# A change to a kernel

A Trainium2 kernel in raw Bass. Each change is traced through the code before it is run; then its result is given, and at the end why.

## The inputs

From the reference program:

~~~python
D_MODEL = 1024
BATCH = 1
SEQ = 512
DEPTH = 2
GRID_W = 64
CTX_LEN = 256
HEAD_DIM = 128
A_Q_HEADS = 4
A_KV_HEADS = 2
B_Q_HEADS = 4
B_KV_HEADS = 2
A_GROUP = A_Q_HEADS // A_KV_HEADS
B_GROUP = B_Q_HEADS // B_KV_HEADS
A_QW = A_Q_HEADS * HEAD_DIM
A_KVW = A_KV_HEADS * HEAD_DIM
B_QW = B_Q_HEADS * HEAD_DIM
B_KVW = B_KV_HEADS * HEAD_DIM
ATTN_SECTIONS = (A_QW, A_KVW, A_KVW, B_QW, B_KVW, B_KVW)
ATTN_IN = A_QW + 2 * A_KVW + B_QW + 2 * B_KVW
ATTN_MIX = A_QW + B_QW
ATTN_SCALE = HEAD_DIM ** -0.5
Q_BLOCK = 128
WINDOW = 128
ROPE_THETA = 10000.0
ROPE_AXIS_DIM = HEAD_DIM // 2
GLA_HEADS = 4
GLA_KEY_DIM = D_MODEL // 2
GLA_VAL_DIM = D_MODEL
GLA_DK = GLA_KEY_DIM // GLA_HEADS
GLA_DV = GLA_VAL_DIM // GLA_HEADS
GLA_IN = 2 * GLA_KEY_DIM + 2 * GLA_VAL_DIM
GLA_GATE_RANK = 16
GLA_GATE_NORM = 16.0
GLA_CHUNK = 64
D_FF = 2816
CONV_W = 3
N_ATTN_LAYERS = (DEPTH + 1) // 2
N_GLA_LAYERS = DEPTH // 2
DEEPNORM_ALPHA = (2 * DEPTH) ** 0.25
EPS = 1e-6
def setup_inputs(seed: int = 0) -> dict:
    key = jax.random.key(seed)
    ks = jax.random.split(key, 23)
    def nrm(k, shape, scale):
        return jax.random.normal(k, shape, jnp.float32) * scale
    d, f = D_MODEL, D_FF
    na, ng = N_ATTN_LAYERS, N_GLA_LAYERS
    return {
        'x': nrm(ks[0], (BATCH, SEQ, d), 1.0),
        'c': nrm(ks[1], (BATCH, d), 1.0),
        'ctx': nrm(ks[2], (BATCH, CTX_LEN, d), 1.0),
        'c_ctx': nrm(ks[3], (d,), 1.0),
        'ada_w': nrm(ks[4], (DEPTH, d, 6 * d), 0.5 * d ** -0.5),
        'ada_b': nrm(ks[5], (DEPTH, 6 * d), 0.01),
        'ln_g': 1.0 + nrm(ks[6], (DEPTH, 2, d), 0.02),
        'ln_b': nrm(ks[7], (DEPTH, 2, d), 0.02),
        'ffn_w_up': nrm(ks[8], (DEPTH, d, 2 * f), d ** -0.5),
        'ffn_conv_w': nrm(ks[9], (DEPTH, CONV_W, 2 * f), CONV_W ** -0.5),
        'ffn_conv_b': nrm(ks[10], (DEPTH, 2 * f), 0.01),
        'ffn_w_down': nrm(ks[11], (DEPTH, f, d), DEEPNORM_BETA * f ** -0.5),
        'attn_w_in': nrm(ks[12], (na, d, ATTN_IN), d ** -0.5),
        'attn_q_norm': 1.0 + nrm(ks[13], (na, HEAD_DIM), 0.02),
        'attn_k_norm': 1.0 + nrm(ks[14], (na, HEAD_DIM), 0.02),
        'attn_sink': nrm(ks[15], (na, B_Q_HEADS), 0.5),
        'attn_w_out': nrm(ks[16], (na, ATTN_MIX, d), DEEPNORM_BETA * ATTN_MIX ** -0.5),
        'gla_w_in': nrm(ks[17], (ng, d, GLA_IN), d ** -0.5),
        'gla_w_a1': nrm(ks[18], (ng, 2, d, GLA_GATE_RANK), d ** -0.5),
        'gla_w_a2': nrm(ks[19], (ng, 2, GLA_GATE_RANK, GLA_KEY_DIM), GLA_GATE_RANK ** -0.5),
        'gla_b_a': 1.0 + nrm(ks[20], (ng, 2, GLA_KEY_DIM), 0.5),
        'gla_head_norm': 1.0 + nrm(ks[21], (ng, GLA_DV), 0.02),
        'gla_w_out': nrm(ks[22], (ng, GLA_VAL_DIM, d), DEEPNORM_BETA * GLA_VAL_DIM ** -0.5),
    }
def setup_inputs(seed=0):
    import zlib
    import numpy as np
    out = dict(_drawn_inputs(seed))
    spreads = {}
    factors = {'ctx': 4.134,
     'c_ctx': 3.07,
     'ada_b': 8.0,
     'ffn_conv_b': 25.443,
     'attn_q_norm': 8.0,
     'attn_k_norm': 8.0,
     'attn_sink': 64.0,
     'gla_w_a1': 3.751,
     'gla_w_a2': 3.864,
     'gla_b_a': 3.005,
     'gla_head_norm': 46.752}
    for name, (base, spread) in spreads.items():
        noise = np.random.default_rng([zlib.crc32(name.encode()), seed]).standard_normal(out[name].shape)
        drawn = base * np.exp(spread * noise) if base else spread * noise
        out[name] = jnp.asarray(drawn.astype(out[name].dtype))
    for name, factor in factors.items():
        out[name] = (out[name] * factor).astype(out[name].dtype)
    return out
~~~

## The kernel

This version passes the check below. Parts that the changes do not touch are left out, as marked.

~~~python
from contextlib import ExitStack, nullcontext
import concourse.bass as bass
from concourse import mybir
FP32 = mybir.dt.float32
FP32R = mybir.dt.float32r
ALU = mybir.AluOpType
ACT = mybir.ActivationFunctionType
AX = mybir.AxisListType
P = 128
D_MODEL = 1024
KT = D_MODEL // P
LAT = 512
CTX = 256
TOK = LAT + CTX
GRID_W = 64
HEAD_DIM = 128
# ... lines 17 to 20 left out
FT = D_FF // P
FF_GROUPS = (8, 8, 6)
CONV_W = 3
GLA_HEADS = 4
GLA_RANK = 16
GLA_CHUNK = 128
GLA_LEVELS = 7
# ... lines 28 to 34 left out
N_ATTN_IN = 16
S_ATTN_OUT = N_ATTN_IN
# ... lines 37 to 45 stand in the diff
ADA_TILES = 48
SH1, SC1, G1, SH2, SC2, G2 = range(0, ADA_TILES, KT)
PAIR_AFTER = (3, 4, 6, 7, 9, 10, 12, 13, 14)
FIRST_PAIRS = [(first + 2 * m) // 2 for m in range(KT // 2) for first in (SH1, SC1)]
# ... lines 50 to 52 left out
VEC = {}
# ... lines 54 to 60 left out
        self.engine, self.sem, self.n, self.extra = engine, sem, 0, 0
# ... lines 62 to 72 left out
def trunk(nc, x_in, vec_in, rep_in, slabs_in, first_in, ada_in, rope_in, band_in, eye_in, a2_in, level_in, out):
    ctx = ExitStack()
    with ctx:
# ... lines 76 to 86 left out
        x_hi = place("x_hi", [KT, TOK], FP32R)
        x_lo = place("x_lo", [KT, TOK], FP32R)
# ... lines 89 to 91 left out
        raw_at = top[0]
# ... lines 93 to 114 left out
        def scratch(at, *shapes, dtype=FP32):
            got = []
            for name, shape in shapes:
                size = 4
                for n in shape:
                    size *= n
                got.append(nc.alloc_sbuf_tensor_at(name, [P, *shape], dtype, offset=at))
                at += (size + 31) // 32 * 32
            assert at <= nc.sbuf_usable_end, (shapes, at, nc.sbuf_usable_end)
            return got, at
# ... lines 125 to 136 left out
        [junk_f], _ = scratch(free_at + 7 * 4 * TOK, ("junk_f", [KT * P]))
        [gla_v, cum], _ = scratch(hid_at, ("gla_v", [TOK // P, 8 * P]), ("cum", [2, GLA_HEADS, TOK]))
        [a2, restart], _ = scratch(ada_at, ("a2", [2, GLA_HEADS * P]), ("restart", [TOK]))
        [gla_g], _ = scratch(ada_at, ("gla_g", [KT, LAT]))
        [gla_k, gla_q], gla_at = scratch(free_at, ("gla_k", [GLA_HEADS, TOK]), ("gla_q", [GLA_HEADS, LAT]))
        [soft], _ = scratch(gla_at, ("soft", [2, TOK]))
# ... lines 143 to 160 stand in the diff
                 "hid_ready", "act_seq", "dve_seq", "pool_seq", "out_done", "ssq_done", "squared", "normed",
                 "roped", "rope_p", "v_turned", "v_copied", "score_done", "shift_done", "exp_done",
# ... lines 163 to 169 stand in the diff
                 "var_done", "std2", "less_mean", "mean_done", "rms_done", "spread", "r_done", "squared_h",
                 "added", "sink_done", "key_r"]
        sem = {n: ctx.enter_context(nc.semaphore(n)) for n in names}
# ... lines 173 to 185 left out
        def square(h):
            return square_a[:, h % 3, :]
# ... lines 188 to 194 stand in the diff
            return h_res[:, 4 * z + c, LAT:TOK]
        def ada_bank(tile):
            return pm[2 + tile % 4 // 2][:, 512 * (tile % 2):512 * (tile % 2) + 2]
        def spread_r(a, b):
            return pm[2][:, a:b]
        def spread_m(a, b):
# ... lines 201 to 208 stand in the diff
            m = 1 << b
            v = (cum[:, z, h, 0:LAT] if src is None else src).rearrange("p (n t) -> p n t", t=2 * m)
            mid = m - 1 if z == 0 else m
            return v[:, :, 0:m], v[:, :, m:2 * m], v[:, :, mid:mid + 1].to_broadcast([P, LAT // (2 * m), m])
        def chunks(v):
            return v.rearrange("p (n t) -> p n t", t=GLA_CHUNK)
        @block.sync
        def _(sp):
# ... lines 217 to 297 left out
            sp.wait_ge(sem["gram_done"], LEVELS * GLA_HEADS)
# ... lines 299 to 309 left out
        def _(pe):
            def slab(base, i, u, hi, lo, tokens, tiles=KT, ready=None, value=0):
                s = base + u + i * 4
                slot, out_p = (base + u) % 2, pm[(base + u) % 2]
                pe.wait_ge(sem["split_lo"], s + 1)
                if not (isinstance(s, int) and s < 2):
                    pe.wait_ge(sem["psum_free"], s - 1)
                for k in range(tiles):
                    if ready is not None:
                        pe.wait_ge(ready, value + k + 1)
                    ks = slice(k * P, (k + 1) * P)
                    for w, x in ((w_hi, hi), (w_hi, lo), (w_lo, hi)):
                        for a, b in HALVES if tokens == TOK else HALVES[:1]:
                            last = pe.matmul(out_p[:, a:b], w[slot][:, ks], x[:, k, a:b],
                                             start=(k == 0 and w is w_hi and x is hi),
                                             stop=(k == tiles - 1 and w is w_lo))
                last.then_inc(sem["slab_done"], 1)
# ... lines 327 to 333 left out
                            pe.wait_ge(sem["psum_free"], base)
# ... lines 335 to 398 left out
            pe.wait_ge(sem["psum_free"], N_ATTN_IN)
# ... lines 400 to 479 left out
                pe.wait_ge(sem["psum_free"], s - 1)
# ... lines 481 to 484 left out
                pe.wait_ge(sem["psum_free"], s)
# ... lines 486 to 509 left out
            def logits(j):
                z, h = j // GLA_HEADS, j % GLA_HEADS
                if j == 0:
                    pe.wait_ge(sem["low_done"], 1)
                    pe.wait_ge(sem["a2_in"], 16)
                    pe.wait_ge(sem["h_ready"], 2 * KT)
                if j >= 2:
                    pe.wait_ge(sem["ld_done"], j - 1)
                for a, b in HALVES:
                    last = pe.matmul(pm[2 + j % 2][:, a:b], a2[0:2 * GLA_RANK, z, h * P:(h + 1) * P],
# ... lines 520 to 547 stand in the diff
                pe.wait_ge(sem["k_done"], q + 1)
                if q >= 1:
                    pe.wait_ge(sem["k_copied"], q)
                for j, c in enumerate(SCAN[q % 2]):
                    last = pe.transpose(pm[2][:, j * P:(j + 1) * P], k_out[:, c * P:(c + 1) * P], eye[:, :])
                last.then_inc(sem["k_turned"], 1)
            def chunk_states(q):
                h = q // 2
                pe.wait_ge(sem["k_copied"], q + 1)
                if q >= 1:
                    pe.wait_ge(sem["s_done"], 5 * q)
                if h >= 1:
                    pe.wait_ge(sem["o_scaled"], 2 * h)
                for j, c in enumerate(SCAN[q % 2]):
                    last = pe.matmul(state_sum(j), k_tok[:, j, :], gla_v[:, c, 2 * h * P:2 * (h + 1) * P],
                                     start=True, stop=True)
                last.then_inc(sem["s_prod"], 1)
            def gram(h, lv):
                n = LEVELS * h + lv
# ... lines 567 to 580 stand in the diff
                    pe.wait_ge(sem["level_used"], LEVELS * (h + 1))
                    pe.wait_ge(sem["q_done"], h + 1)
                    pe.wait_ge(sem["s_done"], 10 * (h + 1))
                for piece in pieces:
                    vt = piece // 2
                    v0 = (2 * h + vt) * P
                    for c in (2 * (piece % 2), 2 * (piece % 2) + 1):
                        dst = pm[3][:, 512 * vt + c * P:512 * vt + (c + 1) * P]
                        cs = slice(c * P, (c + 1) * P)
# ... lines 590 to 592 left out
                if 3 in pieces:
                    last.then_inc(sem["o_done"], 1)
            def head_sums(h):
                pe.wait_ge(sem["o_sq"], 2 * (h + 1))
                for t in range(LAT // P):
                    for vt in range(2):
                        last = pe.matmul(pm[1][:, 512 + t:513 + t], o_buf[:, vt, t * P:(t + 1) * P], ones[:, 0:1],
                                         start=(vt == 0), stop=(vt == 1))
                last.then_inc(sem["o_ssq"], 1)
# ... lines 602 to 605 left out
                last.then_inc(sem["o_spread"], 1)
# ... lines 607 to 625 stand in the diff
                if k == 3:
                    head_sums(GLA_HEADS - 1)
                if k == 6:
                    head_spread(GLA_HEADS - 1)
            first_slabs(S_GLA_OUT, o_hi2, o_lo2, LAT, [(k, sem["o_ready"], k + 1) for k in range(KT)],
# ... lines 631 to 637 left out
        def _(act):
            order = Order(act, sem["act_seq"])
            def split(s, slot):
                act.wait_ge(raw_in[slot % 4], 16 * (s // 4 + 1) if isinstance(s, int) else s)
                act.activation(w_hi[slot % 2][:, :], raw[slot % 4][:, :], ACT.Copy).then_inc(sem["split_hi"], 1)
            def step(base, i, u, evacuate, first=False):
                s = base + u + 4 * i
                act.wait_ge(sem["slab_done"], s + 1)
                if first:
                    evacuate(s, i, u, pm[(base + u) % 2])
                nxt = base + u + 2
                if not (isinstance(s, int) and s + 2 >= N_SLABS):
                    act.wait_ge(raw_in[nxt % 4], 16 * (nxt // 4 + 1) + 16 * i)
                    act.activation(w_hi[nxt % 2][:, :], raw[nxt % 4][:, :], ACT.Copy).then_inc(sem["split_hi"], 1)
                if not first:
                    evacuate(s, i, u, pm[(base + u) % 2])
# ... lines 654 to 661 left out
            def modulate(n, first, tokens, scale, shift):
                act.wait_ge(sem["x_ready"], first + n - 3)
                for c, (a, b) in enumerate(HALVES if tokens == TOK else HALVES[:1]):
                    last = act.activation(mod_t[:, n % 4, a:b], h_res[:, n, a:b], ACT.Identity,
                                          bias=shift[:, n, c:c + 1], scale=scale[:, n, c:c + 1])
# ... lines 667 to 670 left out
            for n in range(KT):
# ... lines 672 to 675 left out
                for c, (a, b) in enumerate(HALVES):
                    last = act.activation(mod_t[:, n % 4, a:b], h_res[:, n, a:b], ACT.Identity,
                                          bias=mods[:, 0, SH1 + n, c:c + 1], scale=mods[:, 0, SC1 + n, c:c + 1])
# ... lines 679 to 681 left out
                act.activation(qkv[:, s, :], src[:, 0:TOK], ACT.Copy).then_inc(sem["psum_free"], 1)
# ... lines 683 to 734 left out
                    last.then_inc(sem["psum_free"], 1)
# ... lines 736 to 749 left out
            def norm_phase(c, tokens):
# ... lines 751 to 753 left out
                if c == 3:
                    for n in range(KT):
                        act.wait_ge(sem["centred"], KT * c + n + 1)
                        act.activation(h_res[:, n, 0:tokens], h_res[:, n, 0:tokens], ACT.Identity, bias=col("ln_b", KT * c + n),
                                       scale=col("ln_g", KT * c + n)).then_inc(sem["h_ready"], 1)
# ... lines 759 to 767 left out
            def ffn(base, layer, tokens):
                s0 = base
                done = FT * layer
                for g, tiles in enumerate(FF_GROUPS):
                    with act.Fori(0, tiles // 2) as i:
                        for u in range(4):
                            def evacuate(s, i, u, src):
                                j = sum(FF_GROUPS[:g]) + 2 * i + u // 2
                                tile = j + FT * (u % 2)
                                pair = done + 2 * i + u // 2
                                acc = (acc_g, acc_v)[u % 2]
                                act.wait_ge(sem["acc_free"], pair + 1)
                                act.activation(acc[:, 0:tokens], src[:, 0:tokens], ACT.Identity,
                                               bias=vec[:, bass.ds(VEC["conv_b"] + 2 * FT * layer + tile, 1)],
                                               scale=vec[:, bass.ds(VEC["conv_w"] + 2 * FT * (CONV_W * layer + 1) + tile, 1)]
                                               ).then_inc(sem["lin_done"], 1)
                                if u % 2 == 1:
                                    act.wait_ge(sem["psum_free"], s)
                                    act.activation(acc_g[:, 0:tokens], acc_g[:, 0:tokens], ACT.Silu).then_inc(
                                        sem["silu_done"], 1)
                                    act.wait_ge(sem["acc_free"], pair + 2)
                                    act.activation(hid_hi[:, bass.ds(2 * i + u // 2, 1), 0:tokens],
                                                   hid_f[:, 0:tokens].rearrange("p (a b) -> p a b", a=1), ACT.Copy).then_inc(sem["hid_split"], 1)
# ... lines 791 to 797 left out
            def take_low(s, i, u, src):
                act.activation(low[0:2 * GLA_RANK, :], src[0:2 * GLA_RANK, 0:TOK], ACT.Copy).then_inc(sem["psum_free"], 1)
                act.wait_ge(sem["psum_free"], s + 1)
                act.sem_inc(sem["low_done"], 1)
            def take_key(s, i, u, src):
                act.activation(gla_k[:, u - 1, :], src[:, 0:TOK], ACT.Copy).then_inc(sem["psum_free"], 1)
            def softplus(h):
                both_ways = (2 * h, 2 * h + 1)
                for j in both_ways:
                    act.wait_ge(sem["logit_done"], j + 1)
                    if j >= 2:
                        act.wait_ge(sem["ld_done"], j - 1)
                    act.activation(soft[:, j % 2, :], pm[2 + j % 2][:, 0:TOK], ACT.Abs, bias=col("b_a", j)).then_inc(
                        sem["abs_done"], 1)
                for j in both_ways:
                    act.wait_ge(sem["abs_done"], j + 1)
                    order.mark(act.activation(soft[:, j % 2, :], soft[:, j % 2, :], ACT.Exp, scale=-1.0))
# ... lines 815 to 824 stand in the diff
                    act.wait_ge(sem["v_turned"], TOK // P + u - 1 + 4 * i)
                    act.activation(v_turn[:, u % 2, :], src[:, 0:TOK], ACT.Copy).then_inc(sem["psum_free"], 1)
                def copy_value(u):
                    act.wait_ge(sem["v_turned"], TOK // P + u + 1 + 4 * i)
                    act.activation(gla_v[:, :, bass.ds(4 * P * i + u * P, P)],
# ... lines 830 to 863 stand in the diff
                    act.wait_ge(sem["split_lo"], S_GLA_OUT)
                else:
                    act.wait_ge(sem["s_prod"], q)
# ... lines 867 to 875 stand in the diff
                if h >= 1:
                    act.wait_ge(sem["level_used"], n)
                if h >= 2:
                    act.wait_ge(sem["o_done"], h - 1)
                act.activation(pairs[:, h % 2, :], level_bank(n), ACT.Copy, scale=2.0).then_inc(sem["level_used"], 1)
            def square_output(h):
                act.wait_ge(sem["o_done"], h + 1)
                if h >= 1:
                    act.wait_ge(sem["o_ready"], 2 * h)
                for vt in range(2):
                    act.activation(o_buf[:, vt, :], pm[3][:, 512 * vt:512 * (vt + 1)], ACT.Square).then_inc(sem["o_sq"], 1)
            def output_std(h):
                act.wait_ge(sem["o_ssq"], h + 1)
                act.activation(small[:, 2, 0:4], pm[1][:, 512:516], ACT.Sqrt, bias=col("eps"), scale=1.0 / (2 * P)).then_inc(
                    sem["o_std"], 1)
            def copy_rms(h):
                act.wait_ge(sem["o_spread"], h + 1)
                if h >= 1:
                    act.wait_ge(sem["o_scaled"], 2 * h)
                act.activation(o_r[:, :], pm[1][:, 512:1024], ACT.Copy).then_inc(sem["o_r_copied"], 1)
            def finish_head(h):
                for vt in range(2):
                    act.wait_ge(sem["o_gated"], 2 * h + vt + 1)
# ... lines 899 to 922 stand in the diff
                if h >= 1:
                    finish_head(h - 1)
            square_output(GLA_HEADS - 1)
            output_std(GLA_HEADS - 1)
            copy_rms(GLA_HEADS - 1)
            finish_head(GLA_HEADS - 1)
# ... lines 929 to 933 left out
        def _(dve):
            order = Order(dve, sem["dve_seq"])
            def rest(s, nxt, i=0):
                dve.wait_ge(sem["split_hi"], s + 1)
                dve.tensor_tensor(w_lo[nxt % 2][:, :], raw[nxt % 4][:, :], w_hi[nxt % 2][:, :].bitcast(FP32),
                                  ALU.subtract).then_inc(sem["split_lo"], 1)
            def step(base, i, u, evacuate=None, first=False):
                s = base + u + 4 * i
                if first:
                    evacuate(s, i, u, pm[(base + u) % 2])
                if not (isinstance(s, int) and s + 2 >= N_SLABS):
                    rest(s + 2, base + u + 2)
                if evacuate is not None and not first:
                    evacuate(s, i, u, pm[(base + u) % 2])
# ... lines 948 to 960 left out
            def take_pair(tile, src):
                got = mods[:, :, :, :].rearrange("p l n c -> p (l n) c")[:, bass.ds(tile, 2), :]
                bias = col("ada_b", tile, 2).unsqueeze(2).to_broadcast([P, 2, 2])
# ... lines 964 to 1009 left out
                dve.wait_ge(sem["psum_free"], h + 1)
# ... lines 1011 to 1102 left out
                    dve.wait_ge(sem["psum_free"], s + 1)
# ... lines 1104 to 1209 left out
                                last.then_inc(sem["psum_free"], 1)
                                if u % 2 == 1:
                                    dve.wait_ge(sem["psum_free"], s + 1)
# ... lines 1213 to 1236 left out
            def decays(j):
                z, h = j // GLA_HEADS, j % GLA_HEADS
                dve.wait_ge(sem["abs_done"], j + 1)
                if j >= 1:
                    dve.wait_ge(sem["ld_done"], j)
                order.mark(dve.tensor_scalar(clipped[:, :], pm[2 + j % 2][:, 0:TOK], col("b_a", j), 0.0, ALU.add, ALU.min))
                order.wait()
                dve.wait_ge(sem["log_done"], j + 1)
                order.mark(dve.tensor_tensor(clipped[:, :], clipped[:, :], soft[:, j % 2, :], ALU.subtract))
                order.wait()
                order.mark(dve.tensor_tensor_scan(cum[:, z, h, :], restart[:, :], clipped[:, :], 0.0, ALU.mult, ALU.add))
                order.wait()
                last = dve.tensor_copy(chunk_sum[:, z, h, :].unsqueeze(2), chunks(cum[:, z, h, :])[:, :, P - 1:P])
                if z == 1:
                    order.mark(last)
                    order.wait()
# ... lines 1253 to 1291 stand in the diff
                if h >= 1:
                    dve.wait_ge(sem["o_done"], h)
                for j in range(5):
                    n = 5 * q + j
                    dst, src = state(z, STATE[z][j]), state_sum(j)
                    if j == 0:
                        dve.tensor_copy(dst, src).then_inc(sem["s_done"], 1)
                    else:
                        dve.wait_ge(sem["s_done"], n)
# ... lines 1301 to 1311 stand in the diff
            def scale_output(h):
                dve.wait_ge(sem["o_r_copied"], h + 1)
                for vt in range(2):
                    dve.scalar_tensor_tensor(o_buf[:, vt, :], pm[3][:, 512 * vt:512 * (vt + 1)], col("head_norm", vt),
                                             o_r[:, :], ALU.mult, ALU.mult).then_inc(sem["o_scaled"], 1)
            def output_low(h):
                for vt in range(2):
# ... lines 1319 to 1345 stand in the diff
            output_rms(GLA_HEADS - 1)
            scale_output(GLA_HEADS - 1)
            output_low(GLA_HEADS - 1)
            fuse(2)
            residual_phase(S_GLA_OUT, LAT, ALPHA, norm=2)
# ... lines 1351 to 1354 left out
        def _(pool):
            order = Order(pool, sem["pool_seq"])
            def low_part(first, tokens):
                for n in range(KT):
                    pool.wait_ge(sem["x_hi_done"], first + n + 1)
                    pool.tensor_tensor(x_lo[:, n, 0:tokens], mod_t[:, n % 4, 0:tokens], x_hi[:, n, 0:tokens].bitcast(FP32),
                                       ALU.subtract).then_inc(sem["x_ready"], 1)
            for s in range(N_ATTN_IN):
                if s < 6:
                    pool.wait_ge(sem["psum_free"], s + 1)
                    if s >= 3:
                        pool.wait_ge(sem["ssq_done"], s - 2)
                    pool.tensor_tensor(square(s), qkv[:, s, :], qkv[:, s, :], ALU.mult).then_inc(sem["squared"], 1)
# ... lines 1368 to 1379 left out
            sums_phase(1, TOK)
            low_part(2 * KT, TOK)
# ... lines 1382 to 1388 stand in the diff
                    last = pool.tensor_tensor(q_in[z][:, :], q_in[z][:, :], gla_q[:, h, :], ALU.mult)
                last.then_inc(sem["q_done"], 1)
            def gate_output(h):
                for vt in range(2):
                    pool.wait_ge(sem["o_scaled"], 2 * h + vt + 1)
                    pool.tensor_tensor(o_buf[:, vt, :], o_buf[:, vt, :], gla_g[:, 2 * h + vt, :], ALU.mult).then_inc(
# ... lines 1395 to 1418 stand in the diff
            pool.wait_ge(sem["o_ready"], KT)
# ... lines 1420 to 1423 left out
def _units():
    heads = [("b", h) for h in range(N_HEADS)] + [("a", h) for h in range(N_HEADS)]
    for group, h in heads:
        kv = h // (N_HEADS // N_KV)
        for q0 in (0, P, LAT, 2 * P, 3 * P, LAT + P):
            band = None
            if q0 >= LAT:
                keys = [(LAT, TOK)]
            elif group == "a":
                keys = [(0, LAT), (LAT, TOK)]
            else:
                lo, hi = max(q0 - P, 0), min(q0 + 2 * P, LAT)
                keys = [(lo, hi), (LAT, TOK)]
                band = ([(0, 0)] if lo < q0 else []) + ([(hi - P - lo, 2 * P)] if hi > q0 + P else [])
            spans, at = [], 0
            for a, b in keys:
                while a < b:
                    n = min(b - a, 512 - at % 512)
                    spans.append((at, a, a + n))
                    at, a = at + n, a + n
# ... lines 1444 to 1448 left out
def _slabs(attn_w_in, attn_w_out, gla_w_in, gla_w_a1, gla_w_out, ffn_w_up, ffn_w_down):
    import numpy as np
    def cut(w, n, rows=None):
        w = w[:, n * P:(n + 1) * P] if rows is None else w[rows[0] * P:rows[1] * P, n * P:(n + 1) * P]
        full = np.zeros((KT * P, P), w.dtype)
        full[:w.shape[0], :w.shape[1]] = w
        return full.reshape(KT, P, P).transpose(1, 0, 2).reshape(P, KT * P)
    def ffn(layer):
        got, first = [], 0
        for tiles in FF_GROUPS:
            for j in range(first, first + tiles):
                got += [cut(ffn_w_up[layer], j), cut(ffn_w_up[layer], FT + j)]
            got += [cut(ffn_w_down[layer], n, (first, first + tiles)) for n in range(KT)]
            first += tiles
# ... lines 1463 to 1469 stand in the diff
    return a.reshape(-1, P).T
def kernel(x, c, ctx, c_ctx, ada_w, ada_b, ln_g, ln_b, ffn_w_up, ffn_conv_w, ffn_conv_b, ffn_w_down,
           attn_w_in, attn_q_norm, attn_k_norm, attn_sink, attn_w_out,
           gla_w_in, gla_w_a1, gla_w_a2, gla_b_a, gla_head_norm, gla_w_out):
# ... lines 1474 to 1481 left out
    got = run_bass_kernel_spmd(nc, [arrays], core_ids=[0]).results[0]["out"]
    return np.ascontiguousarray(np.asarray(got).transpose(2, 1, 0).reshape(1, LAT, D_MODEL))
def build(nc, arrays):
    args = [nc.dram_tensor(n, a.shape, mybir.dt.from_np(a.dtype), kind="ExternalInput").ap() for n, a in arrays.items()]
    args.append(nc.dram_tensor("out", [P, KT, LAT], FP32, kind="ExternalOutput").ap())
    trunk(nc, *args)
def _arrays(np, x, c, ctx, c_ctx, ada_w, ada_b, ln_g, ln_b, ffn_w_up, ffn_conv_w, ffn_conv_b, ffn_w_down,
# ... lines 1489 to 1495 left out
        _columns(gla_b_a), _columns(gla_head_norm), np.full((P, 1), EPS, np.float32)], axis=1)
# ... lines 1497 to 1511 left out
    first, second = np.arange(P)[:, None], np.arange(P)[None, :]
    level = []
# ... lines 1514 to 1520 stand in the diff
        "first_ada": first_ada, "ada": ada, "rope": rope, "band": band, "eye": np.eye(P), "a2": a2,
        "level": np.stack(level, axis=1)}
    return {n: np.ascontiguousarray(a, dtype=np.float32) for n, a in out.items()}
~~~

## The check

Each version is built for the chip and then run in the instruction-level simulator with its race detector on. The run must end, and the outputs must be finite and agree with the reference within bounds. A version can fail by a data race, a semaphore race, a deadlock, NaN or inf, wrong values, a read of memory that it has not written, or a refusal by the build. The simulator fills memory that was never written with NaN and refuses most reads of bytes that still belong to an earlier tile.

## Change 1, to the kernel above

~~~diff
--- before.py
+++ after.py
@@ -37,9 +37,10 @@
 S_FFN0 = S_ATTN_OUT + KT
 N_FFN = 2 * FT + KT * len(FF_GROUPS)
 S_GLA = S_FFN0 + N_FFN
-N_GLA_ALL = 1 + 4 + 8
-N_GLA_LAT = 4 + 8
-S_GLA_OUT = S_GLA + N_GLA_ALL + N_GLA_LAT
+S_GLA_Q = S_GLA + 1 + GLA_HEADS
+S_GLA_V = S_GLA_Q + GLA_HEADS
+S_GLA_G = S_GLA_V + KT
+S_GLA_OUT = S_GLA_G + KT
 S_FFN1 = S_GLA_OUT + KT
 S_LAST_UP = S_FFN0 + 2 * (FF_GROUPS[0] + FF_GROUPS[1]) + 2 * KT
 N_SLABS = S_FFN1 + N_FFN
@@ -143,18 +144,18 @@
         [clipped, low], _ = scratch(cond_rep_at, ("clipped", [TOK]), ("low", [TOK]))
         [v_turn], _ = scratch(gla_at, ("v_turn", [2, TOK]))
         [k_out], k_out_end = scratch(cond_rep_at, ("k_out", [TOK]))
-        level = nc.alloc_sbuf_tensor_at("level", [P, 2 * GLA_LEVELS, P], mybir.dt.uint8, offset=k_out_end)
-        [q_in0], q_in_end = scratch(k_out_end + 2 * GLA_LEVELS * P, ("q_in0", [LAT]))
+        level = nc.alloc_sbuf_tensor_at("level", [P, GLA_LEVELS, P], mybir.dt.uint8, offset=k_out_end)
+        [q_in0], q_in_end = scratch(k_out_end + GLA_LEVELS * P, ("q_in0", [LAT]))
         assert q_in_end <= cond_rep_at + 8 * KT * P
         [q_in1, o_buf], _ = scratch(gla_at, ("q_in1", [LAT]), ("o_buf", [2, LAT]))
         q_in = [q_in0, q_in1]
-        both_b = nc.alloc_sbuf_tensor_at("both_b", [P, 2, LAT], FP32, offset=raw_at + 3 * 4 * KT * P)
+        sides2 = nc.alloc_sbuf_tensor_at("sides2", [P, 2, LAT], FP32, offset=raw_at + 3 * 4 * KT * P)
         k_tok = nc.alloc_sbuf_tensor_at("k_tok", [P, 5, P], FP32, offset=raw_at)
-        [level_f], _ = scratch(gla_at, ("level_f", [2 * GLA_LEVELS, P]))
+        [level_f], _ = scratch(gla_at, ("level_f", [GLA_LEVELS, P]))
         [chunk_sum, decay], _ = scratch(sums_at, ("chunk_sum", [2, GLA_HEADS, 6]), ("decay", [2, GLA_HEADS, 6]))
         [o_hi2, o_lo2], at = scratch(x_at, ("o_hi2", [KT, LAT]), ("o_lo2", [KT, LAT]), dtype=FP32R)
-        [pairs, fade, both_a, o_r], _ = scratch(
-            at, ("pairs", [2, LAT]), ("fade", [4, LAT]), ("both_a", [1, LAT]), ("o_r", [LAT]))
+        [pairs, sides0, sides1, o_r], _ = scratch(
+            at, ("pairs", [2, LAT]), ("sides0", [2, LAT]), ("sides1", [2, LAT]), ("o_r", [LAT]))
         pm = [ctx.enter_context(nc.psum_tensor(f"pm{j}", [P, 1024], FP32)) for j in range(4)]
         names = ["split_hi", "split_lo", "slab_done", "psum_free", "ada_done", "ada_taken", "rep_in", "rep_done", "rep_spread",
                  "vec_in", "const_in", "cond_done", "ones_done", "x_ready",
@@ -163,7 +164,7 @@
                  "probs_done", "turned", "turn_copied", "pv_done", "pv_copied", "o_hi", "residual", "summed",
                  "stat_done", "h_ready", "mod_f", "x_hi_done", "centred", "std_done", "lin_done", "silu_done",
                  "acc_free", "hid_split", "a2_in", "level_in", "level_done", "low_done", "logit_done",
-                 "abs_done", "log_done", "ld_done", "diff_done", "fade_done", "both_done", "gram_done",
+                 "abs_done", "log_done", "ld_done", "diff_done", "fade_done", "sides_done", "gram_done",
                  "level_used", "q_diff", "q_exp", "q_done", "k_diff", "k_exp", "k_done", "k_turned",
                  "k_copied", "s_prod", "s_done", "decay_done", "o_done", "o_sq", "o_ssq", "o_spread",
                  "o_r_copied", "o_std", "o_rms", "o_scaled", "o_gated", "o_hi_done", "o_ready", "exp_sink",
@@ -188,7 +189,7 @@
         def col(name, k=0, n=1):
             return vec[:, bass.ds(VEC[name] + k, n)]
         HALVES = ((0, LAT), (LAT, TOK))
-        LEVELS = 1 + 2 * GLA_LEVELS
+        LEVELS = 1 + GLA_LEVELS
         SCAN = ((4, 5, 0, 1, 2), (5, 4, 3, 2, 1))
         STATE = ((3, 0, 1, 2, 3), (0, 3, 2, 1, 0))
         def state(z, c):
@@ -201,8 +202,8 @@
             return pm[3][:, a:b]
         def state_sum(j):
             return (pm[1][:, 256 * j:256 * (j + 1)] if j < 4 else pm[3][:, 0:256])
-        def both(m):
-            return both_a[:, 0, :] if m % 3 == 2 else both_b[:, m % 3, :]
+        def sides(m):
+            return (sides0, sides1, sides2)[m % 3]
         def level_bank(n):
             return pm[0][:, 512 * (n % 2):512 * (n % 2) + LAT]
         def segments(b, z, h, src=None):
@@ -520,28 +521,28 @@
                                      low[0:2 * GLA_RANK, a:b], start=True, stop=True)
                 last.then_inc(sem["logit_done"], 1)
             first_slabs(S_GLA, x_hi, x_lo, TOK, modulated(2))
-            for n in range(GLA_HEADS):
+            for n in range(2 * GLA_HEADS):
                 if n >= 1:
-                    slab(S_GLA, 0, n + 1, x_hi, x_lo, TOK)
-                logits(2 * n)
-                logits(2 * n + 1)
-            s_v = S_GLA + 1 + GLA_HEADS
+                    slab(S_GLA, 0, n + 1, x_hi, x_lo, TOK if n < GLA_HEADS else LAT)
+                if n % 2 == 0:
+                    logits(n)
+                    logits(n + 1)
             with pe.Fori(0, 2) as i:
                 def turn_v(u):
-                    pe.wait_ge(sem["psum_free"], s_v + u + 1 + 4 * i)
+                    pe.wait_ge(sem["psum_free"], S_GLA_V + u + 1 + 4 * i)
                     pe.wait_ge(sem["v_copied"], TOK // P + u - 1 + 4 * i)
                     for t in range(TOK // P):
                         last = pe.transpose(pm[2 + u % 2][:, t * P:(t + 1) * P], v_turn[:, u % 2, t * P:(t + 1) * P],
                                             eye[:, :])
                     last.then_inc(sem["v_turned"], 1)
                 for u in range(4):
-                    slab(s_v, i, u, x_hi, x_lo, TOK)
+                    slab(S_GLA_V, i, u, x_hi, x_lo, TOK)
                     if u >= 1:
                         turn_v(u - 1)
                 turn_v(3)
-            with pe.Fori(0, 3) as i:
+            with pe.Fori(0, 2) as i:
                 for u in range(4):
-                    slab(S_GLA + N_GLA_ALL, i, u, x_hi, x_lo, LAT)
+                    slab(S_GLA_G, i, u, x_hi, x_lo, LAT)
             pe.wait_ge(sem["psum_free"], S_GLA_OUT)
             pe.wait_ge(sem["v_copied"], TOK // P + 8)
             def turn_keys(q):
@@ -567,14 +568,14 @@
                 if n >= 2:
                     pe.wait_ge(sem["level_used"], n - 1)
                 if lv > 0:
-                    m = (LEVELS - 1) * h + lv - 1
-                    pe.wait_ge(sem["both_done"], m + 1)
-                    lhs, rhs = both(m), both(m)
+                    m = GLA_LEVELS * h + lv - 1
+                    pe.wait_ge(sem["sides_done"], m + 1)
+                    keys, queries = sides(m)[:, 0, :], sides(m)[:, 1, :]
                 else:
-                    lhs, rhs = gla_k[:, h, :], gla_q[:, h, :]
+                    keys, queries = gla_k[:, h, :], gla_q[:, h, :]
                 for c in range(4):
                     cs = slice(c * P, (c + 1) * P)
-                    last = pe.matmul(level_bank(n)[:, cs], lhs[:, cs], rhs[:, cs], start=True, stop=True)
+                    last = pe.matmul(level_bank(n)[:, cs], keys[:, cs], queries[:, cs], start=True, stop=True)
                 last.then_inc(sem["gram_done"], 1)
             def head_output(h, pieces=range(4)):
                 if 0 in pieces:
@@ -607,19 +608,18 @@
             for h in range(GLA_HEADS):
                 for lv in range(LEVELS):
                     gram(h, lv)
-                    if h >= 1 and lv in (1, 2, 3, 4):
-                        head_output(h - 1, (lv - 1,))
-                    if lv == 5:
+                    if h >= 1 and lv in (1, 2):
+                        head_output(h - 1, (2 * lv - 2, 2 * lv - 1))
+                    if lv == 3:
                         turn_keys(2 * h)
-                    if h >= 1 and lv == 7:
+                    if h >= 1 and lv == 4:
                         head_sums(h - 1)
-                    if h >= 1 and lv == 8:
+                    if h >= 1 and lv == 5:
                         head_spread(h - 1)
-                    if lv == 10:
+                    if lv == 6:
                         chunk_states(2 * h)
-                    if lv == 11:
                         turn_keys(2 * h + 1)
-                    if lv == 13:
+                    if lv == 7:
                         chunk_states(2 * h + 1)
             head_output(GLA_HEADS - 1)
             def last_head(k):
@@ -815,10 +815,13 @@
                 order.wait()
                 for j in both_ways:
                     act.activation(soft[:, j % 2, :], soft[:, j % 2, :], ACT.Ln, bias=1.0).then_inc(sem["log_done"], 1)
+            def take_query(s, i, u, src):
+                act.activation(gla_q[:, u - 1 - GLA_HEADS, :], src[:, 0:LAT], ACT.Copy, scale=P ** -0.5).then_inc(sem["psum_free"], 1)
             step(S_GLA, 0, 0, take_low)
-            for n in range(GLA_HEADS):
-                step(S_GLA, 0, n + 1, take_key)
-                softplus(n)
+            for n in range(2 * GLA_HEADS):
+                step(S_GLA, 0, n + 1, take_key if n < GLA_HEADS else take_query)
+                if n % 2 == 0:
+                    softplus(n // 2)
             act.wait_ge(sem["ld_done"], 2 * GLA_HEADS)
             with act.Fori(0, 2) as i:
                 def take_value(s, i, u, src):
@@ -830,34 +833,37 @@
                                    pm[2 + u % 2][:, 0:TOK].rearrange("p (a b) -> p a b", b=P), ACT.Copy).then_inc(
                         sem["v_copied"], 1)
                 for u in range(4):
-                    step(S_GLA + 1 + GLA_HEADS, i, u, take_value)
+                    step(S_GLA_V, i, u, take_value)
                     if u >= 1:
                         copy_value(u - 1)
                 copy_value(3)
-            def take_query(s, i, u, src):
-                act.activation(gla_q[:, u, :], src[:, 0:LAT], ACT.Copy, scale=P ** -0.5).then_inc(sem["psum_free"], 1)
             def take_gate(s, i, u, src):
                 act.activation(gla_g[:, bass.ds(4 * i + u, 1), :], src[:, 0:LAT].rearrange("p (a b) -> p a b", a=1),
                                ACT.Silu).then_inc(sem["psum_free"], 1)
-            for u in range(4):
-                step(S_GLA + N_GLA_ALL, 0, u, take_query)
             with act.Fori(0, 2) as i:
                 for u in range(4):
-                    step(S_GLA + N_GLA_ALL + 4, i, u, take_gate)
+                    step(S_GLA_G, i, u, take_gate)
             INV = 1.0 / 16.0
             act.activation(decay[:, :, :, :].rearrange("p a b c -> p (a b c)"),
                            chunk_sum[:, :, :, :].rearrange("p a b c -> p (a b c)"), ACT.Exp, scale=INV).then_inc(
                 sem["decay_done"], 1)
+            act.wait_ge(sem["decay_done"], 1)
+            act.activation(chunk_sum[:, :, :, :].rearrange("p a b c -> p (a b c)"),
+                           chunk_sum[:, :, :, :].rearrange("p a b c -> p (a b c)"), ACT.Copy, scale=INV).then_inc(
+                sem["decay_done"], 1)
+            act.wait_ge(sem["decay_done"], 2)
             act.wait_ge(sem["slab_done"], S_GLA_OUT)
             def key_decay(q):
                 h = q // 2
+                if q >= 1:
+                    act.wait_ge(sem["k_turned"], q)
                 if q % 2 == 0:
-                    act.wait_ge(sem["k_diff"], h + 1)
-                    src = k_out[:, :]
+                    for c in SCAN[0]:
+                        cs = slice(c * P, (c + 1) * P)
+                        last = act.activation(k_out[:, cs], cum[:, 0, h, cs], ACT.Exp, bias=chunk_sum[:, 0, h, c:c + 1], scale=-INV)
                 else:
-                    act.wait_ge(sem["k_turned"], q)
-                    src = cum[:, 1, h, :]
-                act.activation(k_out[:, :], src, ACT.Exp, scale=INV).then_inc(sem["k_exp"], 1)
+                    last = act.activation(k_out[:, P:TOK], cum[:, 1, h, P:TOK], ACT.Exp, scale=INV)
+                last.then_inc(sem["k_exp"], 1)
             def copy_keys(q):
                 act.wait_ge(sem["k_turned"], q + 1)
                 if q == 0:
@@ -867,9 +873,13 @@
                 act.activation(k_tok[:, :, :], pm[2][:, 0:5 * P].rearrange("p (a b) -> p a b", b=P), ACT.Copy).then_inc(
                     sem["k_copied"], 1)
             def query_decay(h):
-                act.wait_ge(sem["q_diff"], h + 1)
+                if h >= 1:
+                    act.wait_ge(sem["o_done"], h)
                 act.activation(q_in[0][:, :], cum[:, 0, h, 0:LAT], ACT.Exp, scale=INV)
-                act.activation(q_in[1][:, :], q_in[1][:, :], ACT.Exp, scale=INV).then_inc(sem["q_exp"], 1)
+                for c in range(4):
+                    cs = slice(c * P, (c + 1) * P)
+                    last = act.activation(q_in[1][:, cs], cum[:, 1, h, cs], ACT.Exp, bias=chunk_sum[:, 1, h, c:c + 1], scale=-INV)
+                last.then_inc(sem["q_exp"], 1)
             def diagonal(h):
                 n = LEVELS * h
                 act.wait_ge(sem["gram_done"], n + 1)
@@ -899,24 +909,24 @@
                     act.activation(o_hi2[:, 2 * h + vt, :], o_buf[:, vt, :], ACT.Copy).then_inc(sem["o_hi_done"], 1)
             key_decay(0)
             for h in range(GLA_HEADS):
-                for lv in range(LEVELS - 1):
-                    m = (LEVELS - 1) * h + lv
+                for b in range(GLA_LEVELS):
+                    m = GLA_LEVELS * h + b
                     act.wait_ge(sem["diff_done"], m + 1)
-                    act.activation(fade[:, m % 4, :], fade[:, m % 4, :], ACT.Exp, scale=INV).then_inc(sem["fade_done"], 1)
-                    if lv == 1:
+                    act.activation(sides(m)[:, :, :], sides(m)[:, :, :], ACT.Exp, scale=INV).then_inc(sem["fade_done"], 1)
+                    if b == 0:
                         diagonal(h)
-                    if h >= 1 and lv == 6:
+                    if h >= 1 and b == 2:
                         square_output(h - 1)
-                    if lv == 7:
+                    if b == 3:
                         copy_keys(2 * h)
+                    if b == 4:
+                        if h >= 1:
+                            output_std(h - 1)
                         key_decay(2 * h + 1)
-                    if h >= 1 and lv == 8:
-                        output_std(h - 1)
-                    if h >= 1 and lv == 9:
+                    if h >= 1 and b == 5:
                         copy_rms(h - 1)
-                    if lv == 10:
+                    if b == 6:
                         query_decay(h)
-                    if lv == 12:
                         copy_keys(2 * h + 1)
                 if h + 1 < GLA_HEADS:
                     key_decay(2 * h + 2)
@@ -1253,39 +1263,44 @@
                     last = dve.tensor_tensor(cum[:, z, h, :], cum[:, z, h, :], clipped[:, :], ALU.subtract)
                 last.then_inc(sem["ld_done"], 1)
             step(S_GLA, 0, 0)
-            for n in range(GLA_HEADS):
+            for n in range(2 * GLA_HEADS):
                 step(S_GLA, 0, n + 1)
-                decays(2 * n)
-                decays(2 * n + 1)
+                if n % 2 == 0:
+                    decays(n)
+                    decays(n + 1)
             with dve.Fori(0, 2) as i:
                 for u in range(4):
-                    step(S_GLA + 1 + GLA_HEADS, i, u)
-            with dve.Fori(0, 3) as i:
+                    step(S_GLA_V, i, u)
+            with dve.Fori(0, 2) as i:
                 for u in range(4):
-                    step(S_GLA + N_GLA_ALL, i, u)
+                    step(S_GLA_G, i, u)
             dve.wait_ge(sem["psum_free"], S_GLA_OUT)
             dve.wait_ge(sem["v_copied"], TOK // P + 8)
-            dve.wait_ge(sem["decay_done"], 1)
+            dve.wait_ge(sem["decay_done"], 2)
             dve.wait_ge(sem["level_in"], 16)
             dve.tensor_copy(level[:, :, :], level_f[:, :, :]).then_inc(sem["level_done"], 1)
             dve.wait_ge(sem["level_done"], 1)
-            def totals(z, h, n):
-                return chunk_sum[:, z, h, 0:n].unsqueeze(2).to_broadcast([P, n, P])
             def level_diff(m):
-                if m >= GLA_HEADS * (LEVELS - 1):
+                if m >= GLA_HEADS * GLA_LEVELS:
                     return
-                h, lv = m // (LEVELS - 1), m % (LEVELS - 1)
-                if m >= 4:
-                    dve.wait_ge(sem["both_done"], m - 3)
-                left, right, mid = segments(lv // 2, lv % 2, h)
-                to_left, to_right, _ = segments(lv // 2, lv % 2, h, fade[:, m % 4, :])
-                dve.tensor_tensor(to_left, mid, left, ALU.subtract)
-                dve.tensor_tensor(to_right, right, mid, ALU.subtract).then_inc(sem["diff_done"], 1)
-            def key_diff(h):
-                if h >= 1:
-                    dve.wait_ge(sem["k_turned"], 2 * h)
-                dve.tensor_tensor(chunks(k_out[:, :]), totals(0, h, 6), chunks(cum[:, 0, h, :]), ALU.subtract).then_inc(
-                    sem["k_diff"], 1)
+                h, b = m // GLA_LEVELS, m % GLA_LEVELS
+                if m >= 3:
+                    dve.wait_ge(sem["gram_done"], LEVELS * ((m - 3) // GLA_LEVELS) + (m - 3) % GLA_LEVELS + 2)
+                for z in range(2):
+                    left, right, mid = segments(b, z, h)
+                    to_left, _, _ = segments(b, z, h, sides(m)[:, z, :])
+                    _, to_right, _ = segments(b, z, h, sides(m)[:, 1 - z, :])
+                    dve.tensor_tensor(to_left, mid, left, ALU.subtract)
+                    last = dve.tensor_tensor(to_right, right, mid, ALU.subtract)
+                last.then_inc(sem["diff_done"], 1)
+            def level_sides(m):
+                if m >= GLA_HEADS * GLA_LEVELS:
+                    return
+                h = m // GLA_LEVELS
+                dve.wait_ge(sem["fade_done"], m + 1)
+                dve.tensor_tensor(sides(m)[:, 0, :], sides(m)[:, 0, :], gla_k[:, h, 0:LAT], ALU.mult)
+                dve.tensor_tensor(sides(m)[:, 1, :], sides(m)[:, 1, :], gla_q[:, h, :], ALU.mult).then_inc(
+                    sem["sides_done"], 1)
             def scan(q):
                 h, z = q // 2, q % 2
                 dve.wait_ge(sem["s_prod"], q + 1)
@@ -1301,11 +1316,6 @@
                         c = SCAN[z][j]
                         dve.scalar_tensor_tensor(dst, state(z, STATE[z][j - 1]), decay[:, z, h, c:c + 1], src,
                                                  ALU.mult, ALU.add).then_inc(sem["s_done"], 1)
-            def query_diff(h):
-                if h >= 1:
-                    dve.wait_ge(sem["o_done"], h)
-                dve.tensor_tensor(chunks(q_in[1][:, :]), totals(1, h, 4), chunks(cum[:, 1, h, 0:LAT]), ALU.subtract).then_inc(
-                    sem["q_diff"], 1)
             def output_rms(h):
                 dve.wait_ge(sem["o_std"], h + 1)
                 dve.reciprocal(small[:, 3, 0:4], small[:, 2, 0:4]).then_inc(sem["o_rms"], 1)
@@ -1319,27 +1329,25 @@
                     dve.wait_ge(sem["o_hi_done"], 2 * h + vt + 1)
                     dve.tensor_tensor(o_lo2[:, 2 * h + vt, :], o_buf[:, vt, :], o_hi2[:, 2 * h + vt, :].bitcast(FP32),
                                       ALU.subtract).then_inc(sem["o_ready"], 1)
-            key_diff(0)
-            for m in range(3):
+            for m in range(2):
                 level_diff(m)
+            level_sides(0)
             for h in range(GLA_HEADS):
-                for lv in range(LEVELS - 1):
-                    level_diff((LEVELS - 1) * h + lv + 3)
-                    n = LEVELS * h + lv + 1
+                for b in range(GLA_LEVELS):
+                    m = GLA_LEVELS * h + b
+                    level_diff(m + 2)
+                    level_sides(m + 1)
+                    if h >= 1 and b == 4:
+                        output_rms(h - 1)
+                    if h >= 1 and b == 5:
+                        scale_output(h - 1)
+                    n = LEVELS * h + b + 1
                     dve.wait_ge(sem["gram_done"], n + 1)
                     dve.wait_ge(sem["level_used"], n)
-                    dve.copy_predicated(chunks(pairs[:, h % 2, :]), level[:, lv, :].unsqueeze(1).to_broadcast([P, 4, P]),
+                    dve.copy_predicated(chunks(pairs[:, h % 2, :]), level[:, b, :].unsqueeze(1).to_broadcast([P, 4, P]),
                                         chunks(level_bank(n))).then_inc(sem["level_used"], 1)
-                    if h >= 1 and lv == 7:
-                        output_rms(h - 1)
-                    if h >= 1 and lv == 9:
-                        scale_output(h - 1)
-                    if lv == 8:
-                        query_diff(h)
-                    if lv == 11:
+                    if b == 6:
                         scan(2 * h)
-                    if lv == 12 and h + 1 < GLA_HEADS:
-                        key_diff(h + 1)
                 scan(2 * h + 1)
                 if h >= 1:
                     output_low(h - 1)
@@ -1382,7 +1390,9 @@
             pool.wait_ge(sem["psum_free"], S_GLA_OUT)
             def fade_keys(q):
                 pool.wait_ge(sem["k_exp"], q + 1)
-                pool.tensor_tensor(k_out[:, :], k_out[:, :], gla_k[:, q // 2, :], ALU.mult).then_inc(sem["k_done"], 1)
+                for a, b in ((0, 3 * P), (LAT, TOK)) if q % 2 == 0 else ((P, TOK),):
+                    last = pool.tensor_tensor(k_out[:, a:b], k_out[:, a:b], gla_k[:, q // 2, a:b], ALU.mult)
+                last.then_inc(sem["k_done"], 1)
             def fade_queries(h):
                 pool.wait_ge(sem["q_exp"], h + 1)
                 for z in range(2):
@@ -1395,24 +1405,10 @@
                         sem["o_gated"], 1)
             fade_keys(0)
             for h in range(GLA_HEADS):
-                for lv in range(LEVELS - 1):
-                    b, z = lv // 2, lv % 2
-                    m = (LEVELS - 1) * h + lv
-                    pool.wait_ge(sem["fade_done"], m + 1)
-                    if m >= 3:
-                        pool.wait_ge(sem["gram_done"], LEVELS * ((m - 3) // (LEVELS - 1)) + (m - 3) % (LEVELS - 1) + 2)
-                    sides = (gla_k, gla_q) if z == 0 else (gla_q, gla_k)
-                    for side in range(2):
-                        last = pool.tensor_tensor(segments(b, z, h, both(m))[side],
-                                                  segments(b, z, h, fade[:, m % 4, :])[side],
-                                                  segments(b, z, h, sides[side][:, h, 0:LAT])[side], ALU.mult)
-                    last.then_inc(sem["both_done"], 1)
-                    if lv == 8:
-                        fade_keys(2 * h + 1)
-                    if h >= 1 and lv == 10:
-                        gate_output(h - 1)
-                    if lv == 12:
-                        fade_queries(h)
+                fade_keys(2 * h + 1)
+                if h >= 1:
+                    gate_output(h - 1)
+                fade_queries(h)
                 if h + 1 < GLA_HEADS:
                     fade_keys(2 * h + 2)
             gate_output(GLA_HEADS - 1)
@@ -1463,7 +1459,7 @@
         return got
     got = [cut(attn_w_in[0], n) for n in ATTN_COLS] + [cut(attn_w_out[0], n) for n in range(KT)] + ffn(0)
     rank = np.concatenate([gla_w_a1[0, 0], gla_w_a1[0, 1]], axis=1)
-    got += [cut(rank, 0)] + [cut(gla_w_in[0], n) for n in (*range(4, 16), *range(0, 4), *range(16, 24))]
+    got += [cut(rank, 0)] + [cut(gla_w_in[0], n) for n in (*range(4, 8), *range(0, 4), *range(8, 24))]
     got += [cut(gla_w_out[0], n) for n in range(KT)] + ffn(1)
     return np.stack(got)
 def _columns(a):
@@ -1514,7 +1510,7 @@
     for b in range(GLA_LEVELS):
         m = 1 << b
         pair = (first // (2 * m) == second // (2 * m)) & (first // m != second // m)
-        level += [pair & (first < second), pair & (first > second)]
+        level.append(pair)
     out = {
         "x": tokens.T.reshape(KT, P, TOK).transpose(1, 0, 2), "vec": vec, "cond_rep": cond_rep,
         "slabs": _slabs(attn_w_in, attn_w_out, gla_w_in, gla_w_a1, gla_w_out, ffn_w_up, ffn_w_down),
~~~

### Trace

1. Hunks in order.
- Constants: `S_GLA_Q/V/G` replace `N_GLA_ALL`, `N_GLA_LAT`.
- Buffers: `level`, `level_f` shrink to 7 rows; `fade`, `both_a`, `both_b` give way to `sides0/1/2`.
- Names: `both_done` becomes `sides_done`; `LEVELS` goes from 15 to 8.
- PE: nine projection slabs with logits on even n, V and G loops, gram with separate keys and queries, new positions for head and state work.
- ACT: queries evacuated early, decay by `bias=chunk_sum`, `chunk_sum` scaled in place, exp over `[2, LAT]`.
- DVE: four differences per level, then the multiplies; `key_diff`, `query_diff` gone.
- Pool: only `fade_keys`, `gate_output`, `fade_queries`.
- Host: slab order and symmetric masks.

2. Slab numbers. S_FFN0 = 24, N_FFN = 44 + 24 = 68, S_GLA = 92. Then Q = 97, V = 101, G = 109, OUT = 117. The old value was 92 + 13 + 12 = 117. Host order is rank, `range(4, 8)`, `range(0, 4)`, `range(8, 24)`: k at 93..96, q at 97..100, v at 101..108, g at 109..116. `take_query` has u = 5..8, so indices u-1-4 = 0..3. All match.

3. Do bytes fit? x_hi and x_lo hold 2·24576 = 49152. o_hi2 and o_lo2 take 32768, pairs 4096, sides0 and sides1 8192, o_r 2048: 47104. sides2 is 4096 bytes, exactly raw slot 3. `q_in0` starts 896 bytes past k_out_end, a multiple of 32.

4. Is early `gla_q` safe? It lies at free_at+12288..20480; `soft` and `v_turn` start at gla_at = free_at+20480. Slab 97's evacuation follows slabs 92..96, so the modulation inputs have been consumed. V writes only from gla_at on. No overlap among the printed buffers.

5. Logit phase, for a cycle. PE: slabs 92, 93, logits 0, 1; n=1 slab 94; n=2 slab 95, logits 2, 3 (ld_done 1, 2); n=4 and n=6 give 4..7. Slab 95 needs split_lo 96, which DVE issues in step u=1 before `decays(0)`. ACT runs `softplus(0..3)` at n = 0, 2, 4, 6, matching `decays(n)`, `decays(n+1)`. ACT's `ld_done, 8` still precedes the V phase, which protects soft/v_turn. It also precedes gla_g, which lies over a2 and restart. No cycle.

6. Does `chunk_sum` scaling race? The first activation reads it into `decay`; the second waits `decay_done, 1`; bias readers come after `decay_done, 2`. DVE wrote it before ld_done 8 and no longer reads it. The old exponent was (total - cum)/16; the new one is cum·(-1/16) + total/16. Scaling by a power of two is exact, and the Trainium skill's ScalarE page gives scale and bias as one fused multiply-add, so the value is sound. z=1 queries use the same form.

7. Is part of `k_out` read unwritten? q even: ACT writes chunks 4,5,0,1,2; Pool multiplies 0:384 and 512:768; PE transposes SCAN[0]. Chunk 3 is untouched by all three. q odd: ACT and Pool cover 128:768, and SCAN[1] is 5,4,3,2,1. Reuse waits `k_turned, q`, after Pool's k_done. For q=0 the old owner is `clipped`, of the same size, closed by ld_done 8.

8. Who orders ACT's new write of `q_in1` over `level_f`? DVE waits level_done before any diff; `query_decay(0)` follows ACT's wait diff_done 7. Later heads wait `o_done, h`, after head h-1's PE reads. Closed.

9. Mathematics of a level. z=0 writes left differences to side 0 (keys), right to side 1 (queries). z=1 writes left to side 1, right to side 0. Each side is fully written: for m=1, 256 left and 256 right elements. The old z=1 multiplied left by gla_q and right by gla_k, so the factors agree. All exponents are non-positive, since cum falls, so the unmasked products stay finite. keys.T @ queries gives [key, query]; old products had key and query roles by half and the same mask orientation. The union of the two masks is `pair`. Levels 0..6 cover every off-diagonal pair, and the diagonal stays 2·k·q.

10. sides ring. `level_diff(3)` waits gram_done 2, the gram of m=0. m=10 waits 8·1+0+2 = 10, gram n=9, which is m=7. m=27 waits 8·3+3+2 = 29, gram n=28, m=24. Exp waits diff_done m+1, the multiply waits fade_done m+1, gram waits sides_done m+1. Each in-place step has a semaphore, including the DVE → ACT → DVE round trip. First write of sides2 follows `psum_free` 117; SP's retained wait is `gram_done, LEVELS * GLA_HEADS` = 32, the last gram.

11. Lookahead deadlock? DVE at b needs exp of b+1 before its own copy. Head h≥1:
- b=0: exp 1 lies behind `diagonal(h)`, which needs gram 8h+1 and level_used 8h; both precede.
- b=2: exp 3 lies behind `square_output`, needing head_output at lv 1, 2. gram 2 needs level_used 8h+1 and sides 1; s_done 10h came from the previous scans.
- b=3: exp 4 lies behind copy_keys, needing turn_keys at lv 3; gram 3 needs level_used 8h+2, from b=0.
- b=4: exp 5 needs head_sums at lv 4: level_used 8h+3, from b=1.
- b=5: exp 6 needs copy_rms, hence head_spread at lv 5: level_used 8h+4 and output_rms, which DVE ran at b=4.

12. The tightest is b=6: `level_sides` of the next head needs ACT past query_decay, copy_keys(2h+1), key_decay(2h+2), finish_head(h-1). PE at lv 6 runs chunk_states(2h) with s_done 10h and o_scaled 2h (DVE b=5), then turn_keys(2h+1) on k_done 2h+2. Pool's order fade_keys(2h+1), gate_output(h-1), fade_queries(h), fade_keys(2h+2) matches. None waits for scan(2h), which comes later on DVE. Only chunk_states(2h+1) at lv 7 does, after gram 7 whose sides came at b=5. For h=3 the helpers return.

13. PSUM banks. gram n waits level_used n-1, so bank n%2 is free. pm3: head_output waits s_done 10h, chunk_states waits o_scaled 2h. pm1: head_sums comes after that s_done wait, and chunk_states(2h) after o_scaled, past ACT's reads. pm2: turn_keys waits k_copied q. States: scan waits o_done h. pairs: diagonal waits o_done h-1 for h≥2. All closed.

14. Operands. ACT takes [P,1] biases; DVE inputs are SBUF over 128 partitions; Pool touches no PSUM. The SP lines for level_in and the slab loop are left out, so their waits cannot be judged.

15. Weighing. No fault follows from the printed lines. The riskiest new access is the in-place reuse of `sides(m)` by three engines, closed by `dve.wait_ge(sem["gram_done"], LEVELS * ((m - 3) // GLA_LEVELS) + (m - 3) % GLA_LEVELS + 2)`. The b=6 lookahead also resolves. The forecast is a pass, with the unseen SP waits as residual risk.

Verdict before the run: it passes the check (chance of passing: 87 in 100).

### Result

The version passed the check. It also gave the right result on a Trainium2 chip.

## Why change 1 passed

A near version deadlocked:

~~~text
DeadlockException: Deadlock detected!
simulate(): machine quiescent with 61 timeline(s) still parked — deadlock:
  core 0 I-12013: parked on SemWait { wait: SyncWait { sync_type: semaphore, id: 156, ant_name: Some("fade_done"), wait_mode: sem_ge_imm, wait_value: Some(14), wait_reg: None }, receive_overhead_ns: 7 }
  core 0 I-13212: parked on SemWait { wait: SyncWait { sync_type: semaphore, id: 178, ant_name: Some("o_scaled"), wait_mode: sem_ge_imm, wait_value: Some(1), wait_reg: None }, receive_overhead_ns: 35 }
[cut]
~~~

From that version to this one:

~~~diff
--- before.py
+++ after.py
@@ -615,9 +615,8 @@
                     if h >= 1 and lv == 4:
                         head_sums(h - 1)
-                    if lv == 5:
-                        chunk_states(2 * h)
                     if h >= 1 and lv == 5:
                         head_spread(h - 1)
                     if lv == 6:
+                        chunk_states(2 * h)
                         turn_keys(2 * h + 1)
                     if lv == 7:
@@ -917,17 +916,16 @@
                     if b == 0:
                         diagonal(h)
+                    if h >= 1 and b == 2:
+                        square_output(h - 1)
                     if b == 3:
-                        if h >= 1:
-                            square_output(h - 1)
                         copy_keys(2 * h)
                     if b == 4:
-                        key_decay(2 * h + 1)
                         if h >= 1:
                             output_std(h - 1)
-                    if b == 5:
-                        if h >= 1:
-                            copy_rms(h - 1)
+                        key_decay(2 * h + 1)
+                    if h >= 1 and b == 5:
+                        copy_rms(h - 1)
+                    if b == 6:
                         query_decay(h)
-                    if b == 6:
                         copy_keys(2 * h + 1)
                 if h + 1 < GLA_HEADS:
@@ -1340,4 +1338,8 @@
                     level_diff(m + 2)
                     level_sides(m + 1)
+                    if h >= 1 and b == 4:
+                        output_rms(h - 1)
+                    if h >= 1 and b == 5:
+                        scale_output(h - 1)
                     n = LEVELS * h + b + 1
                     dve.wait_ge(sem["gram_done"], n + 1)
@@ -1345,8 +1347,4 @@
                     dve.copy_predicated(chunks(pairs[:, h % 2, :]), level[:, b, :].unsqueeze(1).to_broadcast([P, 4, P]),
                                         chunks(level_bank(n))).then_inc(sem["level_used"], 1)
-                    if h >= 1 and b == 4:
-                        output_rms(h - 1)
-                    if h >= 1 and b == 5:
-                        scale_output(h - 1)
                     if b == 6:
                         scan(2 * h)
~~~

The tightest place is where head 1 overlaps the output of head 0. On PE, `chunk_states(2)` waits `o_scaled` 2, which `scale_output(0)` on DVE supplies at b=5. That call stands behind `level_sides(13)`, which waits `fade_done` 14. ACT issues exp 13 only after `copy_rms(0)`, which waits `o_spread` 1 from PE's `head_spread(0)`.

This version issues `head_spread(h - 1)` at lv 5 and `chunk_states(2 * h)` only at lv 6, so the chain ends.

The near version put `chunk_states(2 * h)` in front of `head_spread(h - 1)` at lv 5. That closes the ring: `o_scaled` 2, `fade_done` 14, `o_spread` 1, `o_scaled` 2. The message shows the `fade_done` 14 wait. The one on `o_scaled` 1 is likely Pool's `gate_output(0)`, a victim of the ring. The PE and ACT waits are in the cut part.

In the near version `scale_output` also came after the copy at b=5. Moving it before the copy alone would leave it behind `level_sides(13)`, so the PE order looks decisive (not run separately). The rule comes from the code: each engine's program meets its waits in order, and a wait in front of the signal it depends on never ends.

The trace in hindsight. Steps 11 and 12 decided it: they put `head_spread` at lv 5, `chunk_states(2h)` at lv 6 and `scale_output` at DVE b=5, the chain that the near run broke.

Step 4 is false in "V writes only from gla_at on": `copy_value` writes `gla_v`, placed at `hid_at`; only `v_turn` is at `gla_at`. Step 12 is false in "Only chunk_states(2h+1) at lv 7 does": `head_output(h)` and `chunk_states(2h+2)` wait `s_done` 10(h+1), which needs scan(2h) too; both come later, so no cycle follows. Step 14 is false in "DVE inputs are SBUF": `copy_predicated` reads `level_bank(n)`, `scan` reads `state_sum(j)` and `scale_output` reads `pm[3]`, all in PSUM, which the Vector engine may read; each of these instructions has only one PSUM tensor input.

Step 4's claim on consumed modulation inputs, step 11's `output_rms` before `head_spread`, and step 14's SP waits rest on left-out lines. The pass settles these for the simulator, and the chip run gave the right result.

To carry over. When a change moves work between levels of interleaved engine programs, follow each wait through every engine in issue order for the first head that overlaps its predecessor, and check that no engine waits on a result ahead of issuing the signal which that result needs.
